# A change to a kernel

A Trainium2 kernel in raw Bass. Each change is traced through the code before it is run; then its result is given, and at the end why.

## The inputs

From the reference program:

~~~python
D_MODEL = 1024
BATCH = 1
SEQ = 256
DEPTH = 1
CTX_LEN = 256
GRID_W = 64
A_HEADS = 4
A_DK = 128
A_DV = 128
A_KW = A_HEADS * A_DK
A_VW = A_HEADS * A_DV
A_CHUNK = 64
B_WIDTH = 512
HYENA_ORDER = 2
HYENA_SHORT = 3
HYENA_EMB = 33
HYENA_BANDS = (HYENA_EMB - 1) // 2
HYENA_FFN = 64
HYENA_FAST_DECAY = 0.3
HYENA_SLOW_DECAY = 1.5
HYENA_TARGET = 1e-2
HYENA_SHIFT = 0.05
HYENA_L1_EPS = 1e-6
D_FF = 2816
N_MOD = 9
RMS_EPS = 1e-6
COL_V = 0
COL_FFW = COL_V + A_VW
COL_FBW = COL_FFW + A_KW
COL_Q = COL_FBW + A_KW
COL_G = COL_Q + A_KW
COL_HY = COL_G + A_VW
COL_MERGE = COL_HY + 3 * B_WIDTH
IN_COLS = COL_MERGE + 2 * D_MODEL
DEPTH_2 = 2
Q_BLOCK = 128
RET_CHUNK = 128
NORM_EPS = 1e-6
DIFF_HEADS = 4
DIFF_HEAD_DIM = 64
DIFF_V_DIM = 2 * DIFF_HEAD_DIM
DIFF_WIDTH = DIFF_HEADS * DIFF_V_DIM
PARTIAL_ROT_DIM = DIFF_HEAD_DIM // 4
PARTIAL_ROPE_THETA = 500000.0
RET_HEADS = 4
RET_KEY_DIM = 128
RET_VAL_DIM = 128
RET_WIDTH = RET_HEADS * RET_VAL_DIM
RET_ROPE_THETA = 10000.0
def setup_inputs(seed=0):
    out = dict(first_inputs(seed))
    for name, value in second_inputs(seed + 1).items():
        if name != "x":
            out[name + "_2"] = value
    return out
def setup_inputs(seed=0):
    import zlib
    import numpy as np
    out = dict(_drawn_inputs(seed))
    spreads = {}
    factors = {'ctx': 7.348,
     'c_ctx': 5.254,
     'hgrn_lb_logits': 8.0,
     'hyena_conv_b': 5.967,
     'hyena_freq1': 4.463,
     'hyena_freq2': 6.006,
     'diff_q_norm_2': 8.0,
     'diff_k_norm_2': 8.0,
     'diff_lam_q2_2': 8.0,
     'diff_subln_2': 5.293,
     'ret_group_norm_2': 7.334,
     'gqa_q_norm_2': 8.0,
     'gqa_k_norm_2': 8.0}
    for name, (base, spread) in spreads.items():
        noise = np.random.default_rng([zlib.crc32(name.encode()), seed]).standard_normal(out[name].shape)
        drawn = base * np.exp(spread * noise) if base else spread * noise
        out[name] = __import__('jax').numpy.asarray(drawn.astype(out[name].dtype))
    for name, factor in factors.items():
        out[name] = (out[name] * factor).astype(out[name].dtype)
    return out
~~~

## The kernel

This version passes the check below. Parts that the changes do not touch are left out, as marked.

~~~python
import math
from contextlib import ExitStack
import numpy as np
import concourse.bass as bass
from concourse import mybir
F32 = mybir.dt.float32
F32R = mybir.dt.float32r
U8 = mybir.dt.uint8
ALU = mybir.AluOpType
ACT = mybir.ActivationFunctionType
AX = mybir.AxisListType.X
ds = bass.ds
P = 128
T = 256
TT = T // P
D = 1024
KD = D // P
# ... lines 18 to 22 left out
COLS = PANEL // KD
ROWK = PANEL // D
SLOTS = 4
UNROLL = 4
LEVELS = (64, 32, 16, 8, 4, 2, 1)
EPS = 1e-6
EPS2 = 1e-5
L1_EPS = 1e-6
TWO_PI_HI, TWO_PI_MID = 6.28125, 0.0019350051879882812
TWO_PI_LO = 2 * math.pi - TWO_PI_HI - TWO_PI_MID
ROUND = 1.5 * 2.0 ** 23
PI_SAFE = 3.1415925
N_MOD, N_WIN = 9 * D // COLS, 6144 // COLS
# ... lines 36 to 76 left out
MATS, NMATS = columns(("ident", P), ("block64", P), ("after", P), ("before", P), ("rot_part", P), ("rot_axial", P),
                      ("rot_ret", P), ("fold", 2))
TABS, NTABS = columns(("cos_part", T), ("sin_part", T), ("cos_axial", T), ("sin_axial", T), ("cos_ret", T),
                      ("sin_ret", T), ("ahead", TT * T), ("behind", TT * T))
HYC, NHYC = columns(("dft", TT * 512), ("dft_back", TT * 512), ("idft", 4 * T))
def shape_constants():
    f4 = np.float32
    p = np.arange(P)
    mats = {n: np.zeros((P, k), f4) for n, (_, k) in MATS.items()}
    mats["ident"][:] = np.eye(P)
    mats["fold"][0:4] = np.tile(np.eye(2), (2, 1))
# ... lines 88 to 103 left out
    tabs = {n: np.zeros((P, k), f4) for n, (_, k) in TABS.items()}
# ... lines 105 to 124 left out
    masks = np.zeros((P, 2 * len(LEVELS) + 1, P), f4)
# ... lines 126 to 140 left out
    posemb = emb.T.reshape(KD, P, T).transpose(1, 0, 2)
    n = 2 * T
    f = np.arange(T)
    def dft(t):
# ... lines 145 to 149 left out
    hyc = {}
# ... lines 151 to 155 left out
    hyc["idft"] = inv.reshape(4, P, T).transpose(1, 0, 2)
    tt = (np.arange(T, dtype=f4) / f4(T - 1)).astype(f4)
    lo, hi = math.log(1e-2) / 1.5, math.log(1e-2) / 0.3
    deltas = np.abs(np.linspace(lo, hi, 512, dtype=f4))
    window = (np.exp(-tt[:, None] * deltas[None]) + f4(0.05)).astype(f4)
    window = window.reshape(TT, P, 512).transpose(1, 0, 2)
    w = (2.0 * math.pi * np.arange(T, dtype=f4) / T).astype(f4)
    bands = np.linspace(1e-4, 15, 16, dtype=f4)
    ang = (w[:, None] * bands[None]).astype(f4)
    z = np.concatenate([tt[:, None], np.cos(ang), -np.sin(ang)], -1).astype(f4)
    zT = np.zeros((P, T), f4)
    zT[:33] = z.T
    def flat(x):
        return np.ascontiguousarray(np.asarray(x, f4).reshape(P, -1))
    return {
        "mats": np.concatenate([mats[k] for k in MATS], 1),
        "tabs": np.concatenate([tabs[k] for k in TABS], 1),
        "masks": np.ascontiguousarray(masks.reshape(P, -1)),
        "posemb": flat(posemb),
        "hyc": np.concatenate([flat(hyc[k]) for k in HYC], 1),
# ... lines 176 to 182 stand in the diff
        def sem(name):
            return ctx.enter_context(nc.semaphore(name))
        landing = sb("landing", [P, SLOTS, PANEL])
# ... lines 186 to 189 left out
        big = sb("big", [P, 50, T])
        bigf = big[:].rearrange("p c t -> p (c t)")
# ... lines 192 to 197 left out
        ones = sb("ones", [P, P])
# ... lines 199 to 203 left out
        ws = sb("ws", [P, 10880])
        ps = ctx.enter_context(nc.psum_tensor("ps", [P, 8, 512], F32))
        def W(at, *shape):
            n = int(np.prod(shape))
            v = ws[:, at:at + n]
            if len(shape) == 2:
                v = v.rearrange("p (a b) -> p a b", b=shape[1])
            if len(shape) == 3:
                v = v.rearrange("p (a b c) -> p a b c", b=shape[1], c=shape[2])
            if len(shape) == 4:
                v = v.rearrange("p (a b c d) -> p a b c d", b=shape[1], c=shape[2], d=shape[3])
            return v
# ... lines 216 to 219 left out
        def m1(name, i=0, n=1):
            a = VEC1[name][0] + i
            return v1[:, a:a + n]
# ... lines 223 to 228 left out
        ident = mt("ident")
        hc = W(0, KD, T)
        pos = W(2048, KD, T)
        mrow = W(4096, UNROLL, COLS)
        mask_in = W(6144, (2 * len(LEVELS) + 1) * P)
        Vx = W(0, TT, 512)
        Vc = W(1024, TT, 512)
        sc = [W(2048, TT, 512), W(3072, TT, 512)]
        lrow = W(4096, 2, 1024)
        lgc = W(6144, TT, 512)
        XC = [W(1024, HEADS * TT, P + 1), W(2056, HEADS * TT, P + 1)]
        S = W(3088, TT, HEADS, T)
        EM = [W(7168, HEADS * TT, P), W(8192, HEADS * TT, P)]
# ... lines 242 to 268 stand in the diff
            a, n = TABS[name]
            return ws[:, a:a + n]
        VD = W(NTABS, TT, 512)
        VR = W(NTABS + 1024, TT, 512)
        VG = W(NTABS + 2048, TT, P)
        tmpA = NTABS + 2304
        nsq = W(tmpA, 4, T)
        nrs = W(tmpA + 1024, 4, T)
        nrot = W(tmpA + 2048, 4, T)
        ew = [W(tmpA, 2, T), W(tmpA + 512, 2, T)]
        wT = [W(tmpA + 3072, 2, TT, T), W(tmpA + 4096, 2, TT, T)]
        rtmp = [W(tmpA, 2 * T), W(tmpA + 512, 2 * T)]
# ... lines 281 to 284 left out
        def hid_chunk(i, t):
            w = t // T
            return big[:, ds(i * w, w), :].rearrange("p c t -> p (c t)")
        def hid_src(t):
            if t == T:
                return lambda i: big[:, ds(i * ROWK, ROWK), :]
# ... lines 291 to 313 left out
        def lsem(name, n=0):
            s = sem(name)
            per[name] = n
            return s
        landed = [sem(f"landed{i}") for i in range(SLOTS)]
        hi_done = sem("hi_done")
        lo_done = sem("lo_done")
        panel_used = sem("panel_used")
        act_hi = sem("act_hi")
        act_lo = sem("act_lo")
        small_in = sem("small_in")
# ... lines 325 to 330 stand in the diff
        out_done = sem("out_done")
        const_set = sem("const_set")
        dve_chain, act_chain = sem("dve_chain"), sem("act_chain")
        dve_link = lsem("dve_link", DVE_LINKS)
        act_link = lsem("act_link", ACT_LINKS)
        c_silu, c_split, c_zero = sem("c_silu"), sem("c_split"), sem("c_zero")
        mod_copied, mod_turned, mod_added = sem("mod_copied"), sem("mod_turned"), sem("mod_added")
        cols_set = sem("cols_set")
        h_set = sem("h_set")
        sums_out = lsem("sums_out", 9)
        sq_done, sum_done, rstd_done = lsem("sq_done", 8), lsem("sum_done", 2), lsem("rstd_done", 2)
        norm_scaled, norm_hi, norm_lo = lsem("norm_scaled", 16), lsem("norm_hi", 16), lsem("norm_lo", 16)
        silu_done, hid_done = sem("silu_done"), sem("hid_done")
        res_done = lsem("res_done", 4)
        win_out = sem("win_out")
        lb_diff, lb_sig, lb_set = sem("lb_diff"), sem("lb_sig"), sem("lb_set")
        cf_done, cln_done, ck_done, csum_done, cdec_done, ckey_done, cst_done, cst_out = (
            sem(n) for n in ("cf_done", "cln_done", "ck_done", "csum_done", "cdec_done", "ckey_done", "cst_done",
                             "cst_out"))
        xf_done, xln_done = sem("xf_done"), sem("xln_done")
        lv_diff, lv_exp, lv_mul, lv_score, lv_sel = (sem("lv_" + n) for n in ("diff", "exp", "mul", "score", "sel"))
        qe_diff, qe_exp, qe_done, o_done, osq_done, osum_done, orstd_done, oa_done = (
            sem(n) for n in ("qe_diff", "qe_exp", "qe_done", "o_done", "osq_done", "osum_done", "orstd_done", "oa_done"))
        conv_done, fl_mm, fl_arg, fl_sin, h3_mm, win_mul, abs_done, l1_mm, kf_mm, kf_done = (
            sem(n) for n in ("conv_done", "fl_mm", "fl_arg", "fl_sin", "h3_mm", "win_mul", "abs_done", "l1_mm", "kf_mm",
                             "kf_done"))
        turn_done, uT_done, uf_mm, pf_done, y_mm, z_done = (
            sem(n) for n in ("turn_done", "uT_done", "uf_mm", "pf_done", "y_mm", "z_done"))
        gate_done = lsem("gate_done", 6)
        gate1_done = sem("gate1_done")
        gate1_on = sem("gate1_on")
        gate_on = lsem("gate_on", 4)
        proj_out = lsem("proj_out", N_PROJ)
        lam_mul, lam_mm, lam_exp, lam_set = (lsem("lam_" + n, 1) for n in ("mul", "mm", "exp", "set"))
        rp_sq, rp_sum, rp_rs = (lsem("rp_" + n, 4) for n in ("sq", "sum", "rs"))
        rp_n, rp_rot, rp_done = lsem("rp_n", 4), lsem("rp_rot", 6), lsem("rp_done", 6)
        sc_mm, sc_max, sc_exp, sc_w, sc_turn, sc_wT = (lsem("sc_" + n, 16) for n in ("mm", "max", "exp", "w", "turn", "wT"))
        pv_mm, pv_out = lsem("pv_mm", 8), lsem("pv_out", 8)
        rt_arg, rt_dec, rt_mm, rt_mul, rt_pv, rt_out = (lsem("rt_" + n, 4) for n in ("arg", "dec", "mm", "mul", "pv", "out"))
# ... lines 370 to 392 left out
        def _(sp):
            for g in range(SLOTS):
                sp.dma_start(landing[:, g], stream[g]).then_inc(landed[g], 16)
            def load(g, s):
                sp.wait_ge(lo_done, g - (SLOTS - 1))
                sp.dma_start(landing[:, s], stream[ds(g, 1)].rearrange("a p n -> p (a n)")).then_inc(landed[s], 16)
# ... lines 399 to 424 left out
        def _(dve):
# ... lines 426 to 428 left out
            def step(ins):
                count[0] += 1
                ins.then_inc(dve_chain, 1)
                dve.wait_ge(dve_chain, count[0])
# ... lines 433 to 444 left out
            def part_low(src, r, r_phase, t):
                dve.wait_ge(act_hi, r + 1)
                v.tensor_tensor(alo[:, r_phase % 2, :, 0:t], src, ahi[:, r_phase % 2, :, 0:t].bitcast(F32),
                                ALU.subtract).then_inc(act_lo, 1)
# ... lines 449 to 459 left out
            def norm_step(k, n, src, gain, shift, dst0, l=None):
                val = (lambda c: at(norm_hi, l, c, base=5 * KD)) if l is not None else (lambda c: c)
                tmp = bigf[:, 4096:4096 + KD * T].rearrange("p (k t) -> p k t", t=T)
                if k == 0:
                    dve.wait_ge(rstd_done, n + 1 if l is None else at(rstd_done, l, n + 1, base=6))
# ... lines 465 to 467 left out
                if k >= 1:
# ... lines 469 to 472 left out
                    if shift is None:
                        v.tensor_tensor(lo, tmp[:, j], hi, ALU.subtract).then_inc(norm_lo, 1)
                    else:
                        v.scalar_tensor_tensor(lo, tmp[:, j], shift(j), hi, ALU.add, ALU.subtract).then_inc(norm_lo, 1)
            def norm(*args):
                for k in range(KD + 1):
                    norm_step(k, *args)
# ... lines 480 to 486 left out
            v.memset(ones[:], 1.0).then_inc(const_set, 1)
# ... lines 488 to 494 left out
            v.tensor_tensor(cparts[:, :, 2:4], cs, cparts[:, :, 0:2].bitcast(F32), ALU.subtract).then_inc(c_split, 1)
            def gcol(n):
                return lambda k: gains[:, n, k:k + 1]
            def mcolumn(n, who):
# ... lines 499 to 508 stand in the diff
                                ).then_inc(mod_added, 1)
            low(0, 0)
            with dve.Fori(0, 2) as i:
                mod_group(i)
# ... lines 513 to 517 left out
            for n, (m, who) in enumerate(((1, 0), (1, 1))):
                v.tensor_scalar(gains[:, n], mod(m, who), 1.0, None, ALU.add).then_inc(cols_set, 1)
            mod_group(2)
            dve.wait_ge(cols_set, 2)
            for n, src, g0 in ((0, h, 3), (1, hc, 5)):
                for half in range(2):
                    def beside(j):
                        norm_step(4 * half + j, n, src, gcol(n), mcolumn(0, n), n * T)
# ... lines 526 to 533 stand in the diff
            for n, (m, who) in enumerate(((2, 0), (2, 1), (8, 0))):
                v.tensor_scalar(gains[:, 5 + n], mod(m, who), 0.5, None, ALU.mult).then_inc(cols_set, 1)
            dve.wait_ge(cols_set, 8)
# ... lines 537 to 564 left out
            v.tensor_tensor(scol[:, 16:24], m1("logit0", 0, 8), m1("logit1", 0, 8), ALU.subtract).then_inc(lb_diff, 1)
            v.tensor_tensor(lrow[:, 0], lrow[:, 0], lrow[:, 1], ALU.subtract).then_inc(lb_diff, 1)
# ... lines 567 to 603 left out
            def diff(m):
# ... lines 605 to 621 left out
                else:
                    x = XC[d][:].rearrange("p (g u) s -> p g u s", u=TT)
                    tot = x[:, :, 0, P:P + 1].to_broadcast([P, HEADS, P])
                    v.tensor_tensor(em.rearrange("p (g u) s -> p g u s", u=TT)[:, :, 0], tot, x[:, :, 0, o:o + P],
                                    ALU.subtract).then_inc(lv_diff, 1)
# ... lines 627 to 667 left out
            v.tensor_tensor(es[1][:, :, 1], total(1, 1), xs[1][:, :, 1, 0:P], ALU.subtract)
            step(v.tensor_tensor(es[1][:, :, 0], total(1, 0), xs[1][:, :, 0, 0:P], ALU.subtract))
# ... lines 670 to 675 left out
            for b in range(2):
                step(v.scalar_tensor_tensor(flatc(Q0 + 2 * b, 2), ps[:, 4 + b], m1("a_norm"),
                                            EMf[1][:, b * 512:(b + 1) * 512], ALU.mult, ALU.mult))
            dve.wait_ge(gate1_on, 1)
            v.tensor_tensor(flatc(Q0, 4), flatc(Q0, 4), flatc(G0, 4), ALU.mult).then_inc(oa_done, 1)
            dve.wait_ge(win_out, N_WIN)
            for c in range(12):
                src = big[:, HY + c]
                dst = big[:, ZC[c // 4] + c % 4]
                step(v.tensor_scalar(dst, src, m1("conv_w", 12 + c), m1("conv_b", c), ALU.mult, ALU.add))
                step(v.scalar_tensor_tensor(dst[:, 1:T], src[:, 0:T - 1], m1("conv_w", c), dst[:, 1:T], ALU.mult, ALU.add))
                last = v.scalar_tensor_tensor(dst[:, 0:T - 1], src[:, 1:T], m1("conv_w", 24 + c), dst[:, 0:T - 1],
                                              ALU.mult, ALU.add)
                if c == 3:
# ... lines 690 to 733 stand in the diff
            dve.wait_ge(z_done, 2)
            dve.wait_ge(oa_done, 1)
            row_stage(G_PA, N_BR, chunk_src(Q0), R_PA, R_PA, T)
            part_low(chunk_src(ZC[0])(0), R_PB, R_PB, T)
# ... lines 738 to 742 left out
            row_stage(G_PB, N_BR, chunk_src(ZC[0]), R_PB, R_PB, T, begun=True)
            dve.wait_ge(gate1_done, 1)
            def gated(b):
                one, two = flatc(MG + 2 * b, 2), flatc(MG + 8 + 2 * b, 2)
                step(v.tensor_tensor(two, two, ps[:, 4 + b], ALU.mult))
# ... lines 748 to 765 left out
            dve.wait_ge(rstd_done, 6)
# ... lines 767 to 770 left out
            with dve.Fori(0, LAYERS) as l:
# ... lines 772 to 781 left out
                v.tensor_tensor(scol[:, 36:37], scol[:, 36:37], m2("lam_init"), ALU.subtract).then_inc(lam_set, 1)
# ... lines 783 to 931 left out
        def _(act):
# ... lines 933 to 935 left out
            def step(ins):
                count[0] += 1
                ins.then_inc(act_chain, 1)
                act.wait_ge(act_chain, count[0])
# ... lines 940 to 949 left out
            def norm_rms(n, bank, l=None):
                act.wait_ge(sum_done, n + 1 if l is None else at(sum_done, l, n + 1, base=6))
                rms(rstd[:, n % 2], ps[:, bank, 0:T], D, 0, step if l is None else lstep).then_inc(rstd_done, 1)
            def norm_high(k, n, shift, dst0, l=None):
# ... lines 954 to 957 left out
                a.activation(xhi[:, k, dst0:dst0 + T], tmp[:, k], ACT.Identity, **bias).then_inc(norm_hi, 1)
# ... lines 959 to 968 left out
            def row_stage(first, n, src, r_phase, t, ready=None):
                phase = first[1] if isinstance(first, tuple) else first
                def body(i, g, s):
# ... lines 972 to 975 left out
                    a.activation(ahi[:, r, :, 0:t], src(i), ACT.Identity).then_inc(act_hi, 1)
                panel_loop(act, first, n, body)
            act.dma_start(v1[:], vec1).then_inc(small_in, 16)
            act.dma_start(mat[:], mats).then_inc(small_in, 16)
            act.dma_start(v2all[:], vec2.rearrange("l p n -> p l n")).then_inc(small_in, 16)
# ... lines 981 to 997 stand in the diff
            act.wait_ge(const_set, 3)
            for b in range(4):
                act.wait_ge(h_set, b + 1)
# ... lines 1001 to 1003 left out
            mod_group(2)
            norm_rms(0, 6)
            norm_rms(1, 7)
            act.wait_ge(mod_added, 1 + 2)
# ... lines 1008 to 1018 stand in the diff
            for b in range(4):
                act.wait_ge(h_set, 4 + b + 1)
                squares(2, h, b)
# ... lines 1022 to 1026 left out
            def win(i):
# ... lines 1028 to 1030 left out
                if i < 2:
                    a.activation(Vx[:, :, i * COLS:(i + 1) * COLS], two, ACT.Identity)
                    last = a.activation(Vc[:, :, i * COLS:(i + 1) * COLS], ctx_two, ACT.Identity)
                elif i < 6:
                    d, half = divmod(i - 2, 2)
                    a.activation(chunks(KF[d] + 2 * half, 2), two, ACT.Sigmoid)
                    last = a.activation(sc[d][:, :, half * COLS:(half + 1) * COLS], ctx_two, ACT.Sigmoid)
                else:
                    c = Q0 if i < 8 else G0 - 4 if i < 10 else HY - 8 if i < 16 else MG - 20
                    last = a.activation(chunks(c + 2 * (i - 6), 2), two, ACT.Silu if i < 8 else ACT.Identity)
# ... lines 1041 to 1046 left out
            for d in range(2):
# ... lines 1048 to 1056 left out
                a.activation(s0[d], ps[:, 2 + d].rearrange("p (g e) -> p g e", e=P), ACT.Identity).then_inc(cst_out, 1)
# ... lines 1058 to 1062 left out
            for m, (d, n) in enumerate(levels[:-1]):
# ... lines 1064 to 1075 left out
            act.wait_ge(win_out, N_WIN)
            a.activation(chunks(G0, 4), chunks(G0, 4), ACT.Silu).then_inc(gate1_on, 1)
            act.wait_ge(qe_diff, 1)
# ... lines 1079 to 1105 stand in the diff
            row_stage(G_PA, N_BR, chunk_src(Q0), R_PA, T)
            row_stage(G_PB, N_BR, chunk_src(ZC[0]), R_PB, T)
            row_stage(G_OUT1, N_OUT, chunk_src(MG), R_OUT1, T, lambda i: act.wait_ge(gate1_done, 1 + i + 1))
# ... lines 1109 to 1120 left out
            with act.Fori(0, LAYERS) as l:
# ... lines 1122 to 1125 left out
                a.activation(v2[:].unsqueeze(1), v2all[:, ds(l, 1), :], ACT.Identity).then_inc(v2_in, 1)
# ... lines 1127 to 1187 left out
                def retained(f):
                    act.wait_ge(rt_pv, at(rt_pv, l, f + 1))
                    a.activation(big[:, RQ + f], ps[:, 1, 0:T], ACT.Identity).then_inc(rt_out, 1)
# ... lines 1191 to 1210 left out
                def branch_high(n, i):
                    g, j = O_BR + n * N_BR + i, R_LAYER + RO_BR + n * N_BR + i
                    act.wait_ge(panel_used, layer_panel(l, g)[0] - 1)
                    a.activation(ahi[:, j % 2, :, 0:T], chunk_src(BRANCHES[n][0])(i), ACT.Identity).then_inc(act_hi, 1)
# ... lines 1215 to 1253 left out
        def _(pe):
            mm = nc.tensor.matmul
# ... lines 1256 to 1317 left out
            def up_stage(g0, which, t, base=None):
                def one(i, g, s, reused):
# ... lines 1320 to 1324 left out
                    if isinstance(i, int) and i == 0 and base is not None:
# ... lines 1326 to 1332 left out
            def halves_of(b):
                return [ps[:, b, 0:T], ps[:, b, T:2 * T]]
            pe.wait_ge(c_split, 1)
            def turn(i, j):
# ... lines 1337 to 1339 left out
                pe.wait_ge(small_in, 48)
                fold = mat[0:4, MATS["fold"][0]:MATS["fold"][0] + 2]
                for c in range(2):
# ... lines 1343 to 1348 stand in the diff
                    for k in range(KD):
                        c, w = cst[:, 4 * k:4 * k + P], slice(k * COLS, (k + 1) * COLS)
                        mm(ps[:, j, 0:COLS], c, whi[:, j % 2, w], start=k == 0, stop=False)
                        last = mm(ps[:, j, 0:COLS], c, wlo[:, j % 2, w], start=False, stop=k == KD - 1)
# ... lines 1353 to 1358 stand in the diff
            mod_group(2)
# ... lines 1360 to 1368 stand in the diff
            pe.wait_ge(hid_done, KFF)
            row_stage(G_DOWN1, N_DOWN, R_DOWN1, R_DOWN1, sums(0, 2 * T), 2 * T, by_banks=True)
            for k in range(KD):
                if k % 2 == 0:
                    pe.wait_ge(sq_done, 8 + k + 2)
                for n in range(2):
                    sq = bigf[:, n * 2048 + k * T:n * 2048 + (k + 1) * T]
                    last = mm(ps[:, n, 0:T], ones[:], sq, start=k == 0, stop=k == KD - 1)
                    if k == KD - 1:
                        last.then_inc(sum_done, 1)
            def win(i):
# ... lines 1380 to 1384 left out
                if i >= 6:
                    last = feature_panel(s, halves_of(bank), 0, T)
# ... lines 1387 to 1403 left out
            for d, order in enumerate(("after", "before")):
# ... lines 1405 to 1411 left out
                mm(ps[:, near], ones[:], lgc[:, far], start=False, stop=True).then_inc(csum_done, 1)
# ... lines 1413 to 1423 left out
            for m, (d, n) in enumerate(levels):
# ... lines 1425 to 1431 left out
                for x in range(HEADS * TT):
                    g, u = divmod(x, TT)
                    o = slice(g * P, (g + 1) * P)
                    if d == 2:
                        last = mm(ps[:, b + u, o], e[:, x], q[:, x * P:(x + 1) * P], start=True, stop=True)
                    elif n < len(LEVELS):
                        last = mm(ps[:, b + u, o], e[:, x], e[:, x], start=True, stop=True)
                    elif u == d:
                        last = mm(ps[:, b, o], e[:, x], e[:, 2 * g + 1 - d], start=True, stop=True)
# ... lines 1441 to 1446 left out
            for g in range(HEADS):
                o = halves_of(4 + g // 2)[g % 2]
                for u in range(TT):
                    mm(o, Vx[:, u, g * P:(g + 1) * P], S[:, u, g], start=u == 0, stop=False)
                for d in range(2):
                    last = mm(o, s0[d][:, g], EMf[d][:, g * T:(g + 1) * T], start=False, stop=d == 1)
            last.then_inc(o_done, 1)
            pe.wait_ge(osq_done, 1)
# ... lines 1455 to 1501 stand in the diff
            row_stage(G_OUT1, N_OUT, R_OUT1, R_OUT1, sums(0), T, by_banks=True)
            norm_sums(4, 6)
            up_stage(G_UP2, 1, T, base=4 * KD)
            row_stage(G_DOWN2, N_DOWN, R_DOWN2, R_DOWN2, sums(0), T, by_banks=True)
            norm_sums(5, 7)
            with pe.Fori(0, LAYERS) as l:
                norm_sums(0, 6, l)
                pe.wait_ge(lam_mul, at(lam_mul, l, 1))
                mm(ps[:, 5, 0:2], ones[:], scol[:, 32:34], start=True, stop=True).then_inc(lam_mm, 1)
                def proj(i):
# ... lines 1512 to 1515 left out
                    if i == 0:
                        last = streamed(s, opened(halves_of(j)), 0, COLS, at(norm_lo, l, 0, base=5 * KD), token=True)
                    elif i < N_VALUES:
                        n = COLS if i < 4 else P
                        last = token_panel(s, [ps[:, j, 0:n], ps[:, j, COLS:COLS + n]], 0, n)
                    else:
                        last = feature_panel(s, halves_of(j), 0, T)
# ... lines 1523 to 1664 left out
def kernel(**inputs):
# ... lines 1666 to 1683 left out
    vec1 = np.concatenate([
# ... lines 1685 to 1687 left out
    vec2 = []
    for l in range(LAYERS):
# ... lines 1690 to 1692 left out
        start = 0.8 - 0.6 * math.exp(-0.3 * l)
        vec2.append(np.concatenate(
# ... lines 1695 to 1697 left out
            + [np.full((P, 1), start, np.float32), np.full((P, 1), 1.0 - start, np.float32)], 1))
    hyw = np.zeros((64, 2176), np.float32)
    hyw[:33, 0:64] = first("hyena_w1")
    hyw[:, 64:128] = first("hyena_w2")
    hyw[:, 128:] = first("hyena_w3")
    def tokens(a):
        return a[0].T.reshape(KD, P, T).transpose(1, 0, 2).reshape(P, KD * T)
    arrays = {
        "stream": np.concatenate(panels, 0), "xT": tokens(x["x"]), "ctxT": tokens(x["ctx"]), "vec1": vec1,
        "vec2": np.stack(vec2), "lbrow": np.broadcast_to(logits.reshape(1, 2048), (P, 2048)), "hyw": hyw,
        **shape_constants(),
    }
    arrays = {f"in_{k}": np.ascontiguousarray(v) for k, v in arrays.items()}
    nc = _bacc.Bacc("TRN2", target_bir_lowering=False, num_devices=1)
# ... lines 1712 to 1717 stand in the diff
    return got.reshape(P, KD, T).transpose(2, 1, 0).reshape(1, T, D)
~~~

## The check

Each version is built for the chip and then run in the instruction-level simulator with its race detector on. The run must end, and the outputs must be finite and agree with the reference within bounds. A version can fail by a data race, a semaphore race, a deadlock, NaN or inf, wrong values, a read of memory that it has not written, or a refusal by the build. The simulator fills memory that was never written with NaN and refuses most reads of bytes that still belong to an earlier tile.

## Change 1, to the kernel above

~~~diff
--- before.py
+++ after.py
@@ -176,7 +176,7 @@
         "window": flat(window),
         "zT": zT,
     }
-def build(nc, stream, xT, ctxT, vec1, vec2, lbrow, hyw, mats, tabs, masks, posemb, hyc, window, zT, out):
+def build(nc, stream, xT, ctxT, vec1, vec2, lbrow, hyw, mats, tabs, masks, posemb, hyc, window, zT, spectra, out):
     with ExitStack() as ctx:
         def sb(name, shape, dt=F32):
             return ctx.enter_context(nc.sbuf_tensor(name, shape, dt))
@@ -242,27 +242,27 @@
         EMf = [W(7168, HEADS * TT * P), W(8192, HEADS * TT * P)]
         Q0, KF, G0, HY, MG = 0, (4, 8), 12, 16, 28
         s0 = [bigf[:, 44 * T + d * 512:44 * T + (d + 1) * 512].rearrange("p (a b) -> p a b", b=P) for d in range(2)]
-        hcon = W(0, NHYC)
-        def hy_const(name, a):
-            b, n = HYC[name]
-            return ws[:, b:b + n].rearrange("p (a b) -> p a b", a=a)
-        dft = [hy_const("dft", TT), hy_const("dft_back", TT)]
-        idft = hy_const("idft", 4)
-        kern = W(NHYC, TT, 2, 512)
-        Kf = W(NHYC + 2048, 4, 512)
-        hwindow = W(NHYC + 4096, TT, 512)
-        h2 = W(NHYC + 5120, T)
-        zfeat = W(NHYC + 5120 + T, T)
-        hyin = W(NHYC + 5120 + 2 * T, 2176)
+        FILT = 5120
+        fdft = W(FILT, 2, TT, 512)
+        hwindow = W(FILT + 2048, TT, 512)
+        zfeat = W(FILT + 3072, T)
+        h2 = W(FILT + 3072 + T, T)
+        hyin = W(FILT + 3072 + 2 * T, 2176)
         hw1, hw2, hw3 = hyin[0:33, 0:64], hyin[0:64, 64:128], hyin[0:64, 128:2176]
+        kern = bigf[:, 6144:8192].rearrange("p (u d c) -> p u d c", u=TT, d=2)
+        absk = bigf[:, 8192:10240]
+        Kst = bigf[:, 10240:12288].rearrange("p (m c) -> p m c", c=512)
+        l1 = bigf[:, 12288:12800]
+        ang = bigf[:, 12288:12800].rearrange("p (a b) -> p a b", b=T)
+        F_MLP, F_ORDER, F_STEPS = 8, 12, 12
+        idft = W(0, 4, T)
+        Kf = W(1024, 2, 4, 512)
+        dft = W(9216, TT, 512)
         ZC = (4, 8, 16)
-        absk = bigf[:, 20 * T:28 * T]
         uT = bigf[:, 20 * T:24 * T].rearrange("p (a b) -> p a b", b=512)
         ptmp = uT
         Pi = bigf[:, 24 * T:28 * T].rearrange("p (a b) -> p a b", b=512)
         Pf = bigf[:, 44 * T:48 * T].rearrange("p (a b) -> p a b", b=512)
-        ang = bigf[:, 44 * T:46 * T].rearrange("p (a b) -> p a b", b=T)
-        l1 = bigf[:, 48 * T:50 * T]
         DQ, DK, GQ, GK, RQ, RK, RG, GT = 0, 4, 8, 12, 14, 18, 22, 26
         tab = W(0, NTABS)
         def tb(name):
@@ -325,6 +325,8 @@
         mask_landed, mask_set = sem("mask_landed"), sem("mask_set")
         x_in = sem("x_in")
         lb_in = sem("lb_in")
+        hy2_in = sem("hy2_in")
+        kf_out = sem("kf_out")
         hy_in = sem("hy_in")
         tab_in = sem("tab_in")
         v2_in = lsem("v2_in", 1)
@@ -499,10 +501,47 @@
                 return lambda k: mcol[:, 8 * n + k, who:who + 1]
             def mod(n, who):
                 return mcol[:, 8 * n:8 * n + 8, who]
+            def sine_argument(n):
+                b, f = (("b1", "fr1"), ("b2", "fr2"))[n]
+                x, k = ang[0:64, 0], ang[0:64, 1]
+                dve.wait_ge(fl_mm, n + 1)
+                step(v.tensor_scalar(x, ps[0:64, 5, 0:T], m1(b)[0:64], m1(f)[0:64], ALU.add, ALU.mult))
+                step(v.tensor_scalar(k, x, 1 / (2 * math.pi), ROUND, ALU.mult, ALU.add))
+                step(v.tensor_scalar(k, k, ROUND, None, ALU.subtract))
+                for part in (TWO_PI_HI, TWO_PI_MID, TWO_PI_LO):
+                    step(v.scalar_tensor_tensor(x, k, -part, x, ALU.mult, ALU.add))
+                v.tensor_scalar(x, x, PI_SAFE, -PI_SAFE, ALU.min, ALU.max).then_inc(fl_arg, 1)
+            def windowed(o, u):
+                dve.wait_ge(h3_mm, 2 * o + u + 1)
+                for d in range(2):
+                    last = v.tensor_tensor(kern[:, u, d], ps[:, 6 + d], hwindow[:, u], ALU.mult)
+                last.then_inc(win_mul, 1)
+            def inverse_norm(o):
+                dve.wait_ge(l1_mm, o + 1)
+                step(v.tensor_scalar(l1, ps[:, 5], L1_EPS, None, ALU.add))
+                step(v.reciprocal(l1, l1))
+            def normed_spectrum(o, m):
+                dve.wait_ge(kf_mm, 4 * o + m + 1)
+                if o and m == 0:
+                    dve.wait_ge(kf_out, 16)
+                v.tensor_tensor(Kst[:, m], ps[:, 6 + m % 2], l1, ALU.mult).then_inc(kf_done, 1)
+            def filter_step(q):
+                if q in (F_MLP + 1, F_MLP + 3):
+                    sine_argument((q - F_MLP) // 2)
+                for o in range(2):
+                    t = q - F_ORDER - o * F_STEPS
+                    if t in (1, 2):
+                        windowed(o, t - 1)
+                    if t == 4:
+                        inverse_norm(o)
+                    if t in (6, 8, 10, 12):
+                        normed_spectrum(o, t // 2 - 3)
             def mod_group(i, beside=lambda j: None):
                 for j in range(UNROLL):
                     low(i * UNROLL + j + 1, (j + 1) % SLOTS)
                     beside(j)
+                    if isinstance(i, int):
+                        filter_step(i * UNROLL + j)
                 dve.wait_ge(mod_turned, i * UNROLL + UNROLL)
                 v.tensor_tensor(mcol[:, ds(i * 8, 8), :], ps[:, 4, 0:16].rearrange("p (c b) -> p c b", b=2),
                                 m1("mod_b", 0, 72)[:, ds(i * 8, 8)].unsqueeze(2).to_broadcast([P, 8, 2]), ALU.add
@@ -526,8 +565,9 @@
                         if half and j == 3:
                             norm_step(KD, n, src, gcol(n), mcolumn(0, n), n * T)
                     mod_group(g0 + half, beside)
-            with dve.Fori(7, N_MOD // UNROLL) as i:
+            for i in range(7, N_MOD // UNROLL):
                 mod_group(i)
+            filter_step(N_MOD)
             dve.wait_ge(mod_added, 1 + N_MOD // UNROLL)
             for n, (m, who) in ((2, (4, 0)), (3, (4, 1)), (4, (7, 0))):
                 v.tensor_scalar(gains[:, n], mod(m, who), 1.0, None, ALU.add).then_inc(cols_set, 1)
@@ -690,44 +730,23 @@
                     last.then_inc(conv_done, 1)
             last.then_inc(conv_done, 1)
             dve.wait_ge(conv_done, 2)
-            for n, (b, f) in enumerate((("b1", "fr1"), ("b2", "fr2"))):
-                a, k = ang[0:64, 0], ang[0:64, 1]
-                dve.wait_ge(fl_mm, n + 1)
-                step(v.tensor_scalar(a, ps[0:64, 0, 0:T], m1(b)[0:64], m1(f)[0:64], ALU.add, ALU.mult))
-                step(v.tensor_scalar(k, a, 1 / (2 * math.pi), ROUND, ALU.mult, ALU.add))
-                step(v.tensor_scalar(k, k, ROUND, None, ALU.subtract))
-                for part in (TWO_PI_HI, TWO_PI_MID, TWO_PI_LO):
-                    step(v.scalar_tensor_tensor(a, k, -part, a, ALU.mult, ALU.add))
-                v.tensor_scalar(a, a, PI_SAFE, -PI_SAFE, ALU.min, ALU.max).then_inc(fl_arg, 1)
+            dve.wait_ge(hy2_in, 64)
             for o in range(2):
-                dve.wait_ge(hy_in, 64)
-                for u in range(TT):
-                    for d in range(2):
-                        dve.wait_ge(h3_mm, 4 * o + 2 * u + d + 1)
-                        v.tensor_tensor(kern[:, u, d], ps[:, 2 * u + d], hwindow[:, u], ALU.mult).then_inc(win_mul, 1)
-                dve.wait_ge(l1_mm, o + 1)
-                step(v.tensor_scalar(l1, ps[:, 4], L1_EPS, None, ALU.add))
-                step(v.reciprocal(l1, l1))
-                for m in range(4):
-                    dve.wait_ge(kf_mm, 4 * o + m + 1)
-                    last = v.tensor_tensor(Kf[:, m], ps[:, m], l1, ALU.mult)
-                last.then_inc(kf_done, 1)
-                dve.wait_ge(kf_done, o + 1)
                 dve.wait_ge(uf_mm, o + 1)
-                ur, ui = ps[:, 4:6], ps[:, 6:8]
-                kr, ki = Kf[:, 0:2], Kf[:, 2:4]
+                ur, ui = ps[:, 0:2], ps[:, 2:4]
+                kr, ki = Kf[:, o, 0:2], Kf[:, o, 2:4]
                 v.tensor_tensor(Pf, ur, kr, ALU.mult)
                 step(v.tensor_tensor(ptmp, ui, ki, ALU.mult))
                 step(v.tensor_tensor(Pf, Pf, ptmp, ALU.subtract))
+                v.tensor_tensor(Pf[0:1, 0], ur[0:1, 0], kr[0:1, 0], ALU.mult).then_inc(pf_done, 1)
                 v.tensor_tensor(Pi, ur, ki, ALU.mult)
                 step(v.tensor_tensor(ptmp, ui, kr, ALU.mult))
                 step(v.tensor_tensor(Pi, Pi, ptmp, ALU.add))
-                v.tensor_tensor(Pf[0:1, 0], ur[0:1, 0], kr[0:1, 0], ALU.mult)
                 v.tensor_tensor(Pi[0:1, 0], ui[0:1, 0], ki[0:1, 0], ALU.mult).then_inc(pf_done, 1)
                 dve.wait_ge(y_mm, o + 1)
                 for c in range(4):
                     z, g = big[:, ZC[0] + c], big[:, ZC[1 + o] + c]
-                    step(v.scalar_tensor_tensor(z, z, m1("hy_bias", 4 * o + c), ps[:, c // 2, (c % 2) * T:(c % 2 + 1) * T],
+                    step(v.scalar_tensor_tensor(z, z, m1("hy_bias", 4 * o + c), ps[:, 6 + c // 2, (c % 2) * T:(c % 2 + 1) * T],
                                                 ALU.mult, ALU.add))
                     last = v.tensor_tensor(z, z, g, ALU.mult)
                 last.then_inc(z_done, 1)
@@ -981,17 +1000,38 @@
             act.dma_start(h[:].rearrange("p k t -> p (k t)"), xT).then_inc(x_in, 16)
             act.dma_start(ws[:, 2048:4096], posemb).then_inc(x_in, 16)
             act.dma_start(ws[:, 0:2048], ctxT).then_inc(x_in, 16)
+            act.dma_start(hyin[0:64], hyw).then_inc(hy_in, 16)
+            act.dma_start(zfeat, zT).then_inc(hy_in, 16)
+            act.dma_start(hwindow.rearrange("p u c -> p (u c)"), window).then_inc(hy_in, 16)
+            act.dma_start(ws[:, FILT:FILT + 2048], hyc[:, 0:2048]).then_inc(hy_in, 16)
             act.wait_ge(small_in, 48)
             a.activation(scol[:, 0:2 * KD], m1("c", 0, 2 * KD), ACT.Silu).then_inc(c_silu, 1)
             act.wait_ge(c_silu, 1)
             act.wait_ge(c_zero, 1)
             a.activation(cst[:, 0:4 * KD].rearrange("p (k b) -> p k b", b=4)[:, :, 0:2],
                          scol[:, 0:2 * KD].rearrange("p (k b) -> p k b", b=2), ACT.Identity).then_inc(c_silu, 1)
+            def spill(o):
+                act.wait_ge(kf_done, 4 * (o + 1))
+                act.dma_start(spectra[o], Kst.rearrange("p m c -> p (m c)")).then_inc(kf_out, 16)
+            def filter_step(q):
+                if q in (F_MLP + 1, F_MLP + 3):
+                    n = (q - F_MLP) // 2
+                    act.wait_ge(fl_arg, n + 1)
+                    a.activation(h2[0:64], ang[0:64, 0], ACT.Sin).then_inc(fl_sin, 1)
+                for o in range(2):
+                    t = q - F_ORDER - o * F_STEPS
+                    if t == 2:
+                        act.wait_ge(win_mul, 2 * (o + 1))
+                        a.activation(absk, kern.rearrange("p u d c -> p (u d c)"), ACT.Abs).then_inc(abs_done, 1)
+                    if t == 13:
+                        spill(o)
             def mod_group(i, beside=lambda j: None):
                 for j in range(UNROLL):
                     act.wait_ge(panel_used, i * UNROLL + (G_MOD + j + 1))
                     a.activation(mrow[0:4, j], ps[0:4, j, 0:COLS], ACT.Identity).then_inc(mod_copied, 1)
                     beside(j)
+                    if isinstance(i, int):
+                        filter_step(i * UNROLL + j)
             with act.Fori(0, 2) as i:
                 mod_group(i)
             act.wait_ge(x_in, 48)
@@ -1008,11 +1048,14 @@
             for n, g0 in ((0, 3), (1, 5)):
                 for half in range(2):
                     mod_group(g0 + half, lambda j: norm_high(4 * half + j, n, mcolumn(0, n), n * T))
-            with act.Fori(7, N_MOD // UNROLL) as i:
+            for i in range(7, N_MOD // UNROLL):
                 mod_group(i)
+            spill(1)
             act.wait_ge(mod_turned, N_MOD)
             act.dma_start(ws[:, 4096:6144], lbrow).then_inc(lb_in, 16)
             act.dma_start(mask_in, masks).then_inc(mask_landed, 16)
+            act.dma_start(dft.rearrange("p u f -> p (u f)"), hyc[:, 0:1024]).then_inc(hy2_in, 16)
+            act.wait_ge(kf_out, 32)
             up_stage(G_UP1, 0, 2 * T)
             act.wait_ge(hid_done, KFF)
             row_stage(G_DOWN1, N_DOWN, hid_src(2 * T), R_DOWN1, 2 * T)
@@ -1079,27 +1122,16 @@
             a.activation(EMf[0], EMf[0], ACT.Exp)
             a.activation(EMf[1], EMf[1], ACT.Exp).then_inc(qe_exp, 1)
             act.wait_ge(o_done, 1)
+            act.dma_start(idft.rearrange("p m t -> p (m t)"), hyc[:, 2048:3072]).then_inc(hy2_in, 16)
+            for o in range(2):
+                act.dma_start(Kf[:, o].rearrange("p m c -> p (m c)"), spectra[o]).then_inc(hy2_in, 16)
             a.activation(EMf[0], ps[:, 4:6].rearrange("p b t -> p (b t)"), ACT.Square).then_inc(osq_done, 1)
             act.wait_ge(osum_done, 1)
             rms(EMf[1], ps[:, 6:8].rearrange("p b t -> p (b t)"), P, 0, step).then_inc(orstd_done, 1)
-            act.wait_ge(oa_done, 1)
-            act.dma_start(hcon, hyc).then_inc(hy_in, 16)
-            act.dma_start(hwindow.rearrange("p u c -> p (u c)"), window).then_inc(hy_in, 16)
-            act.dma_start(zfeat, zT).then_inc(hy_in, 16)
-            act.dma_start(hyin[0:64], hyw).then_inc(hy_in, 16)
             a.activation(chunks(MG, 16), chunks(MG, 16), ACT.Sigmoid).then_inc(gate1_on, 1)
-            for n in range(2):
-                act.wait_ge(fl_arg, n + 1)
-                a.activation(h2[0:64], ang[0:64, 0], ACT.Sin).then_inc(fl_sin, 1)
-            act.wait_ge(conv_done, 2)
             for o in range(2):
-                act.wait_ge(win_mul, 4 * (o + 1))
-                if o:
-                    act.wait_ge(z_done, o)
-                a.activation(absk, kern.rearrange("p u d c -> p (u d c)"), ACT.Abs).then_inc(abs_done, 1)
-                act.wait_ge(l1_mm, o + 1)
                 act.wait_ge(turn_done, o + 1)
-                a.activation(uT, ps[:, 5:7], ACT.Identity).then_inc(uT_done, 1)
+                a.activation(uT, ps[:, 4:6], ACT.Identity).then_inc(uT_done, 1)
             act.wait_ge(oa_done, 1)
             act.wait_ge(z_done, 2)
             act.dma_start(tab, tabs).then_inc(tab_in, 16)
@@ -1343,6 +1375,43 @@
                     last = mm(ps[:, 4, 4 * j + 2 * c:4 * j + 2 * c + 2], mrow[0:4, j, c * P:(c + 1) * P], fold, start=True,
                               stop=True)
                 last.then_inc(mod_turned, 1)
+            def filter_step(q):
+                if q == F_MLP:
+                    pe.wait_ge(hy_in, 64)
+                    mm(ps[0:64, 5, 0:T], hw1, zfeat[0:33], start=True, stop=True).then_inc(fl_mm, 1)
+                if q == F_MLP + 2:
+                    pe.wait_ge(fl_sin, 1)
+                    mm(ps[0:64, 5, 0:T], hw2, h2[0:64], start=True, stop=True).then_inc(fl_mm, 1)
+                for o in range(2):
+                    t = q - F_ORDER - o * F_STEPS
+                    if t in (0, 1):
+                        if t:
+                            pe.wait_ge(win_mul, 2 * o + 1)
+                        elif o:
+                            pe.wait_ge(kf_done, 4)
+                        else:
+                            pe.wait_ge(fl_sin, 2)
+                            pe.wait_ge(rstd_done, 2)
+                        for d in range(2):
+                            last = mm(ps[:, 6 + d], h2[0:64, t * P:(t + 1) * P], hw3[:, (2 * o + d) * 512:(2 * o + d + 1) * 512],
+                                      start=True, stop=True)
+                        last.then_inc(h3_mm, 1)
+                    if t == 3:
+                        pe.wait_ge(abs_done, o + 1)
+                        for x in range(4):
+                            last = mm(ps[:, 5], ones[:], absk[:, x * 512:(x + 1) * 512], start=x == 0, stop=x == 3)
+                        last.then_inc(l1_mm, 1)
+                    if 4 <= t < F_STEPS:
+                        m, u = divmod(t - 4, 2)
+                        if u == 0:
+                            pe.wait_ge(win_mul, 2 * (o + 1))
+                            if m >= 2:
+                                pe.wait_ge(kf_done, 4 * o + m - 1)
+                        for d in range(2):
+                            last = mm(ps[:, 6 + m % 2], fdft[:, d, u, m * P:(m + 1) * P], kern[:, u, d], start=u + d == 0,
+                                      stop=u + d == 2)
+                        if u:
+                            last.then_inc(kf_mm, 1)
             def mod_group(i):
                 for j in range(UNROLL):
                     pe.wait_ge(lo_done, i * UNROLL + (G_MOD + j + 1))
@@ -1353,6 +1422,8 @@
                     last.then_inc(panel_used, 1)
                     if j:
                         turn(i, j - 1)
+                    if isinstance(i, int):
+                        filter_step(i * UNROLL + j)
                 turn(i, UNROLL - 1)
             with pe.Fori(0, 2) as i:
                 mod_group(i)
@@ -1360,9 +1431,7 @@
             pe.wait_ge(const_set, 3)
             norm_sums(0, 6)
             norm_sums(1, 7)
-            for i in range(3, 7):
-                mod_group(i)
-            with pe.Fori(7, N_MOD // UNROLL) as i:
+            for i in range(3, N_MOD // UNROLL):
                 mod_group(i)
             pe.wait_ge(norm_lo, 2 * KD)
             up_stage(G_UP1, 0, 2 * T)
@@ -1455,47 +1524,29 @@
             for g in range(HEADS):
                 last = mm(halves_of(6 + g // 2)[g % 2], ones[:], EMf[0][:, g * T:(g + 1) * T], start=True, stop=True)
             last.then_inc(osum_done, 1)
-            pe.wait_ge(hy_in, 64)
-            pe.wait_ge(oa_done, 1)
-            mm(ps[0:64, 0, 0:T], hw1, zfeat[0:33], start=True, stop=True).then_inc(fl_mm, 1)
-            pe.wait_ge(fl_sin, 1)
-            mm(ps[0:64, 0, 0:T], hw2, h2[0:64], start=True, stop=True).then_inc(fl_mm, 1)
-            pe.wait_ge(fl_sin, 2)
+            pe.wait_ge(hy2_in, 64)
             for o in range(2):
-                if o:
-                    pe.wait_ge(z_done, o)
-                for u in range(TT):
-                    for d in range(2):
-                        mm(ps[:, 2 * u + d], h2[0:64, u * P:(u + 1) * P], hw3[:, (2 * o + d) * 512:(2 * o + d + 1) * 512],
-                           start=True, stop=True).then_inc(h3_mm, 1)
-                pe.wait_ge(abs_done, o + 1)
-                for x in range(4):
-                    last = mm(ps[:, 4], ones[:], absk[:, x * 512:(x + 1) * 512], start=x == 0, stop=x == 3)
-                last.then_inc(l1_mm, 1)
                 if o == 0:
                     pe.wait_ge(conv_done, 1)
+                    pe.wait_ge(oa_done, 1)
+                else:
+                    pe.wait_ge(z_done, 1)
                 for c in range(4):
                     for u in range(TT):
-                        last = nc.tensor.transpose(ps[:, 5 + u, c * P:(c + 1) * P], big[:, ZC[0] + c, u * P:(u + 1) * P], ident)
+                        last = nc.tensor.transpose(ps[:, 4 + u, c * P:(c + 1) * P], big[:, ZC[0] + c, u * P:(u + 1) * P], ident)
                 last.then_inc(turn_done, 1)
-                pe.wait_ge(win_mul, 4 * (o + 1))
-                for m in range(4):
-                    f = slice(m * P, (m + 1) * P)
-                    for u in range(TT):
-                        for d in range(2):
-                            last = mm(ps[:, m], dft[d][:, u, f], kern[:, u, d], start=u + d == 0, stop=u + d == 2)
-                    last.then_inc(kf_mm, 1)
                 pe.wait_ge(uT_done, o + 1)
-                pe.wait_ge(kf_done, o + 1)
                 for m in range(4):
                     for u in range(TT):
-                        last = mm(ps[:, 4 + m], dft[0][:, u, m * P:(m + 1) * P], uT[:, u], start=u == 0, stop=u == 1)
+                        last = mm(ps[:, m], dft[:, u, m * P:(m + 1) * P], uT[:, u], start=u == 0, stop=u == 1)
                 last.then_inc(uf_mm, 1)
-                pe.wait_ge(pf_done, o + 1)
-                for c in range(4):
-                    for m in range(4):
+                for m in range(4):
+                    if m % 2 == 0:
+                        pe.wait_ge(pf_done, 2 * o + m // 2 + 1)
+                    for c in range(4):
                         f = (Pf, Pi)[m // 2][:, m % 2, c * P:(c + 1) * P]
-                        last = mm(halves_of(c // 2)[c % 2], f, idft[:, m], start=m == 0, stop=m == 3)
+                        last = mm(halves_of(6 + c // 2)[c % 2], f, idft[:, m], start=m == 0 and c % 2 == 0, stop=m == 3,
+                                  skip_group_check=True)
                 last.then_inc(y_mm, 1)
             row_stage(G_PA, N_BR, R_PA, R_PA, sums(0), T)
             row_stage(G_PB, N_BR, R_PB, R_PB, sums(4), T, by_banks=True)
@@ -1712,6 +1763,7 @@
     args = {k[3:]: nc.dram_tensor(k, v.shape, _mybir.dt.from_np(v.dtype), kind="ExternalInput").ap()
             for k, v in arrays.items()}
     args["out"] = nc.dram_tensor("out_0", (P, KD * T), _mybir.dt.float32, kind="ExternalOutput").ap()
+    args["spectra"] = nc.dram_tensor("spectra", (2, P, 4 * 512), _mybir.dt.float32).ap()
     build(nc, **args)
     r = _run(nc, [arrays], core_ids=[0])
     got = r.results[0]["out_0"]
~~~

### Trace

1. Hunks in order.
 - `build` takes `spectra`, a DRAM tensor [2, P, 2048].
 - Layout: `fdft` is ws 5120–7168, `hwindow` 7168–8192, `zfeat` 8192–8448, `h2` 8448–8704, `hyin` 8704–10880. In bigf, `kern` is 6144–8192, `absk` 8192–10240, `Kst` 10240–12288, `l1`/`ang` 12288–12800. Later come `idft` ws 0–1024, `Kf` 1024–5120, `dft` 9216–10240. `uT` stays in chunks 20–24, `Pi` in 24–28, `Pf` in 44–48.
 - New semaphores `hy2_in` and `kf_out`.
 - DVE, ACT and PE gain `filter_step` inside `mod_group`, and the loops for groups 7–8 are unrolled.
 - DVE's hyena block is shortened, with U in banks 0–3 and y in banks 6–7.
 - ACT gets early filter DMAs, `spill`, `dft`, `idft` and `Kf` loads. Its hyena block loses `wait_ge(oa_done, 1)` before the DMAs and `wait_ge(conv_done, 2)` before the loop.
 - PE's hyena block uses banks 4–5 for transposes and a new accumulation order.

2. Do the filter regions meet live ws data? `mrow` is W(4096, 4, 256), ending at 5120, so `fdft` starts exactly after it. `hc` and `pos` end at 4096. `lbrow` (4096–6144), `mask_in` (6144–8064) and `dft` (inside `hyin`) overwrite filter constants. ACT issues them after `spill(1)`, which waits `kf_done` 8, and each of those products follows PE's last filter matmul. Closed by that wait.

3. Does the interleaving deadlock? q=8: PE waits `hy_in` 64, from four early DMAs, and posts `fl_mm` 1. q=9: DVE has already issued its `low` for the next panel, then waits `fl_mm` 1; ACT does Sin after `fl_arg`. q=10: PE waits `fl_sin` 1. q=12: PE waits `fl_sin` 2 and `rstd_done` 2, the latter from ACT's `norm_rms` calls after group 2. q=13: DVE windows u=0, and PE waits `win_mul` 1 after its own panel matmuls, so `panel_used` has already advanced. q=14: windowing u=1 and ACT's abs. q=15: l1 matmul. q=16: inverse norm. q=18: first spectrum, from kf finished at q=17. q=24: PE for o=1 waits `kf_done` 4, which DVE supplies at q=24 from `kf_mm` 4 finished at q=23. The last trip has PE end at q=35 with t=11, and DVE take m=3 in `filter_step(36)`. No cycle appears in the printed lines.

4. Is `Kst` overwritten during its spill? `normed_spectrum(1, 0)` waits `kf_out` 16. The second spill starts only after `kf_done` 8, so its increments cannot satisfy that first wait. ACT waits `kf_out` 32 before `up_stage`, so chunks 40–44 and the DRAM copy are both settled. `Kf` is reloaded from DRAM after the same wait. The Trainium skill's page "DMA: Bandwidth & Descriptors" requires the full completion count before dependent data is used, and that is what is waited for.

5. Do bank uses in the filter collide? Banks 6–7 held the norm sums until `rstd_done` 2. A window product frees them through `win_mul`; kf m=2 and m=3 wait `kf_done`. Bank 5 alternates between the MLP and l1, with `fl_arg`/`fl_sin` and the o=1 chain between. Which bank `up_stage` uses first is left out, so nothing is concluded there.

6. Are the ws loads after `o_done` safe? `idft` replaces `Vx`; `Kf` replaces `Vc`, `XC` and most of `S`. PE's last readers of `Vx` and `S` precede `o_done`, and "TensorE: Matmul & The Clock Gate" states that matmuls complete in program order. DVE's reads of `XC` lead to `qe_diff`, which ACT awaited. `hy2_in` counts 16·4 = 64 and consumers wait for all 64. Good.

7. Is the y accumulation right? For bank 6, m=0, c=0 starts and clears the bank's bits; c=1 has `start` false and overwrites its own columns; m=1–3 then add. `Pf` row 0 is fixed before `pf_done` 1 of that order, and `Pi` before the second. The values hold.

8. The waits lost with ACT's removed block: what did `act.wait_ge(conv_done, 2)` cover? DVE's convolution reads `src = big[:, HY + c]` with HY=16 and writes `big[:, ZC[c // 4] + c % 4]`. Trips c=0–3 read 16–19 and write 4–7. Trips c=4–7 read chunks 20–23 and write 8–11. Trips c=8–11 read 24–27 and write 16–19. `conv_done` reaches 1 at `if c == 3` and 2 only after c=11.

9. Who writes chunks 20–23 next? ACT does: `a.activation(uT, ps[:, 4:6], ACT.Identity)`, with `uT` at bigf 20T–24T. Its only new gate is `wait_ge(turn_done, 1)`. PE posts that after `hy2_in` 64, `conv_done` 1, `oa_done` 1 and eight transposes of chunks 4–7. `oa_done` is issued before the convolution begins. ACT's preceding instructions are DMA starts, the Square, rms and the sigmoid over chunks 28–43, none of which awaits c=4–11.

10. Could another edge close it? `hy2_in` comes from DMAs gated by `o_done`, earlier than the convolution. `uf_mm` and `pf_done` lie after the write. DVE waits `conv_done` 2 for itself, which orders its own `ptmp` and `Pi` writes but not ACT's `uT` write. Nothing orders ACT's write of chunks 20–23 after DVE's reads at c=4–7. The overlap is plausible in time too: twelve stepped DVE instructions remain in those four trips, against eight transposes and one activation.

11. The dropped early `oa_done` wait on ACT also leaves `gate1_on` going to 2 before DVE necessarily passes its wait for 1. Both increments come from ACT, whose queue is strict FIFO, so the first still means the Silu is complete. PE's own `oa_done` wait covers banks 4–7.

12. Weighing: the filter phase, the spill and the accumulation trace clean. The `uT` write against the convolution's source reads has no ordering on any schedule, so the race detector should report it; possible wrong values would be secondary. The forecast is a data race in `big` chunks 20–23.

Verdict before the run: it fails with a data race (chance of passing: 6 in 100).

### Result

The version failed with a data race.

~~~text
RaceCondition: Single-core race (core 0)
WRITE(big) without proper synchronization with prior op READ(big) which is DVE instruction #414, but this WRITE is only synchronized with DVE instructions through #413.
Prior Instruction I-1030 : DVE TensorScalarPtr out=[dt.float32@big_set+2048:[[12800, 128], [1, 256]]] in=[dt.float32@big_set+5120:[[12800, 128], [1, 256]], dt.float32@v1_set+121:[[173, 128], [1, 1]], dt.float32@v1_set+145:[[173, 128], [1, 1]]] op0=AluOpType.mult reverse0=False op1=AluOpType.add reverse1=False apply_transpose=False is_tensor_scalar_addr=False is_scalar_tensor_tensor=False is_tensor_tensor_scan=False negate_second_output=False  update:S[dve_chain]++1
Current Instruction I-2989 : ACT Activation wait:S[turn_done]>=1 out=[dt.float32@big_set+5120:[[12800, 128], [1, 1024]]] in=[dt.float32@ps_set+2048:[[4096, 128], [1, 1024]], 0, 1, 0] func=ActivationFunctionType.Identity  update:S[uT_done]++1
~~~

## Trying a fix

Steps 8 to 10 found this fault. Prior I-1030 is DVE #414, trip c=4 reading `big` at 5120 (chunk 20). Current I-2989 is ACT's `uT` write there, gated by `turn_done`, synchronized only through #413. Restore the removed `act.wait_ge(conv_done, 2)` before the loop.

~~~diff
--- before.py
+++ after.py
@@ -1130,4 +1130,5 @@
             rms(EMf[1], ps[:, 6:8].rearrange("p b t -> p (b t)"), P, 0, step).then_inc(orstd_done, 1)
             a.activation(chunks(MG, 16), chunks(MG, 16), ACT.Sigmoid).then_inc(gate1_on, 1)
+            act.wait_ge(conv_done, 2)
             for o in range(2):
                 act.wait_ge(turn_done, o + 1)
~~~

`conv_done` reaches 2 after trip c=11, so both `uT` writes follow every convolution read of chunks 20–23. The convolution needs only `win_out` and the first `gate1_on`, both earlier on ACT, so no cycle appears. Later `uT`, `ptmp`, `Pi` and bank reuse is ordered through `uf_mm`, `pf_done` and `z_done`. The remaining risk is a later fault hidden by this one, such as the y accumulation or left-out lines; it seems small. Chance of passing: 88 in 100.

The patched version passed the check.

The run confirms that the restored wait removes the reported race and that no other failure shows in the simulator; the patched version was not run on a chip. It cures the fault. It also holds the first `uT` write behind trips c=8 to 11, which do not touch chunks 20 to 23, as the kernel before the change did. Raising PE's wait to 2 would also do, but would hold the transposes. In the forecast, "needs only" is false: the convolution also stands behind everything earlier in DVE's program order, such as the product that posts `oa_done` and the reads of `EMf[1]` that ACT's `rms` fills. Some of the DVE lines before it are left out, so the absence of a cycle rests on the run that passed, not on the printed code alone.

## Why change 1 failed

The deciding rule, from the overview page of the Trainium skill, is that engines run in parallel and are ordered only by semaphores. An earlier count of a semaphore covers only the work up to that count. Before the change, ACT itself waited for the final convolution count ahead of its loop, so PE's lower count did no harm. A chip could lose convolution inputs here and give wrong values (not run).

The trace in hindsight. The forecast was right. Steps 8 to 10 decided it: the lost wait, the convolution's source reads, and the lack of any other edge to ACT's write.

Step 4 is false at "chunks 40–44": `Kst` is 10240–12288, and 12288 / 256 = 48, so it covers chunks 40 to 47. Step 10 is false at "twelve stepped DVE instructions remain": each trip has two `step` calls and one plain instruction, so 8 stepped of 12 in all. Step 2 is false at "each of those products": only the eighth product waits for `kf_mm` 8 and so follows PE's last filter matmul, and `kf_done` 8 includes that product. Step 10 is false where it gates all the `hy2_in` DMAs by `o_done`: the `dft` load is issued before `up_stage`, still earlier than the convolution. None of these touches the finding.

Step 5 left the first `up_stage` bank open on omitted lines, and step 6's link from `XC` reads to `qe_diff` rests partly on omitted lines. The patched version, which keeps the rest, settles both for the simulator only.

To carry over. When a change deletes a semaphore wait, list the later accesses that the wait ordered, on that engine and on those that follow from it. Check that for each one some remaining chain of waits, direct or through another engine, covers the last conflicting access, and not just an earlier count of the same semaphore.
